# A change to a kernel

A Trainium2 kernel in raw Bass. Each change is traced through the code before it is run; then its result is given, and at the end why.

## The inputs

From the reference program:

~~~python
D_MODEL = 1024
BATCH = 1
SEQ = 512
DEPTH = 2
MLA_HEADS = 8
MLA_NOPE = 64
MLA_ROPE = 32
MLA_V = 64
Q_LORA = 256
KV_LORA = 256
DIFF_HEADS = 4
DIFF_D = 64
D_FF = 4 * D_MODEL
MLA_WIDTH = MLA_HEADS * MLA_V
DIFF_WIDTH = DIFF_HEADS * 2 * DIFF_D
D_MIX = MLA_WIDTH + DIFF_WIDTH
OFF_CQ = 0
OFF_CKV = OFF_CQ + Q_LORA
OFF_KR = OFF_CKV + KV_LORA
OFF_DQ = OFF_KR + MLA_ROPE
OFF_DK = OFF_DQ + DIFF_HEADS * 2 * DIFF_D
OFF_DV = OFF_DK + DIFF_HEADS * 2 * DIFF_D
P_IN = OFF_DV + DIFF_HEADS * 2 * DIFF_D
Q_BLOCK = 128
ROPE_THETA = 10000.0
EPS = 1e-6
SUBLN_EPS = 1e-5
kernel_name = "hybrid_mla_diffattn_alibi_encoder"
_drawn_inputs = setup_inputs
def setup_inputs(seed: int = 0) -> dict:
    key = jax.random.key(seed)
    ks = jax.random.split(key, 18)
    f32 = jnp.float32
    L = DEPTH
    def w(k, shape, fan_in):
        return jax.random.normal(k, shape, f32) * (fan_in ** -0.5)
    def gain(k, shape):
        return 1.0 + 0.01 * jax.random.normal(k, shape, f32)
    return {
        "x": jax.random.normal(ks[0], (BATCH, SEQ, D_MODEL), f32),
        "w_in": w(ks[1], (L, D_MODEL, P_IN), D_MODEL),
        "g_mix": gain(ks[2], (L, D_MODEL)),
        "g_q": gain(ks[3], (L, Q_LORA)),
        "g_kv": gain(ks[4], (L, KV_LORA)),
        "w_uq": w(ks[5], (L, Q_LORA, MLA_HEADS * (MLA_NOPE + MLA_ROPE)), Q_LORA),
        "w_ukv": w(ks[6], (L, KV_LORA, MLA_HEADS * (MLA_NOPE + MLA_V)), KV_LORA),
        "lam_q1": 0.1 * jax.random.normal(ks[7], (L, DIFF_D), f32),
        "lam_k1": 0.1 * jax.random.normal(ks[8], (L, DIFF_D), f32),
        "lam_q2": 0.1 * jax.random.normal(ks[9], (L, DIFF_D), f32),
        "lam_k2": 0.1 * jax.random.normal(ks[10], (L, DIFF_D), f32),
        "g_sub": gain(ks[11], (L, 2 * DIFF_D)),
        "w_out": w(ks[12], (L, D_MIX, D_MODEL), D_MIX),
        "g_mlp": gain(ks[13], (L, D_MODEL)),
        "w_up": w(ks[14], (L, D_MODEL, D_FF), D_MODEL),
        "w_down": w(ks[15], (L, D_FF, D_MODEL), D_FF),
        "g_final": gain(ks[16], (D_MODEL,)),
    }
def setup_inputs(seed=0):
    import zlib
    import numpy as np
    out = dict(_drawn_inputs(seed))
    spreads = {}
    factors = {'g_mix': 5.301,
     'g_q': 8.0,
     'g_kv': 8.0,
     'lam_q2': 4.606,
     'g_sub': 26.975,
     'g_mlp': 5.051,
     'g_final': 32.244}
    for name, (base, spread) in spreads.items():
        noise = np.random.default_rng([zlib.crc32(name.encode()), seed]).standard_normal(out[name].shape)
        drawn = base * np.exp(spread * noise) if base else spread * noise
        out[name] = __import__('jax').numpy.asarray(drawn.astype(out[name].dtype))
    for name, factor in factors.items():
        out[name] = (out[name] * factor).astype(out[name].dtype)
    return out
~~~

## The kernel

This version passes the check below. Parts that the changes do not touch are left out, as marked.

~~~python
import math
from contextlib import ExitStack
import concourse.bass as bass
from concourse import mybir
F32 = mybir.dt.float32
F32R = mybir.dt.float32r
ALU = mybir.AluOpType
ACT = mybir.ActivationFunctionType
AX_X = mybir.AxisListType.X
P = 128
SEQ, D_MODEL, DEPTH = 512, 1024, 2
KD = D_MODEL // P
TT = SEQ // P
MLA_HEADS, NOPE, ROPE, MLA_V = 8, 64, 32, 64
LORA = 256
KC = LORA // P
DIFF_HEADS, DIFF_D = 4, 64
D_FF = 4 * D_MODEL
QK = NOPE + ROPE
DIFF_W = DIFF_HEADS * 2 * DIFF_D
OFF_CQ, OFF_CKV, OFF_KR = 0, LORA, 2 * LORA
OFF_DQ = OFF_KR + ROPE
OFF_DK = OFF_DQ + DIFF_W
OFF_DV = OFF_DK + DIFF_W
P_IN = OFF_DV + DIFF_W
EPS, SUBLN_EPS = 1e-6, 1e-5
ROPE_THETA = 10000.0
FC = 4
CHUNKS = D_FF // (FC * P)
BLK = 1024
NEGD = SEQ + (TT - 1) * P
C_TABQ, C_TABK, C_NEGD = 0, SEQ, 2 * SEQ
C_SIGN = C_NEGD + NEGD
C_INIT = C_SIGN + DEPTH
C_GSC = C_INIT + DEPTH
C_W = C_GSC + DEPTH
G_MIX, G_MLP = 0, DEPTH * KD
G_FINAL = 2 * DEPTH * KD
G_Q = G_FINAL + KD
G_KV = G_Q + DEPTH * KC
G_SUB = G_KV + DEPTH * KC
G_ROWS = G_SUB + DEPTH
SLOPES = [2.0 ** (-8.0 * (h + 1) / DIFF_HEADS) for h in range(DIFF_HEADS)]
DSTEPS = DIFF_HEADS * TT
MSTEPS = MLA_HEADS * TT
STEPS = DSTEPS + MSTEPS
LATENT_USES = ["cq0", "cq1", "ckv0", "ckv1", "kr"]
HEAD_USES = [f"{d}{g}" for g in range(DIFF_HEADS) for d in ("dk", "dq")]
FIRST_USES = HEAD_USES[:3]
def fillers():
    fill = {n: [] for n in range(STEPS)}
    fill[0].append(("dq1", range(0, KD)))
    for g in range(2, DIFF_HEADS):
        n = TT * (g - 2) + 1
        for use in (f"dk{g}", f"dq{g}"):
            fill[n].append((use, range(0, KD // 2)))
            fill[n + 1].append((use, range(KD // 2, KD)))
            n += 2
    for tt in range(TT):
        fill[DSTEPS - 7 + tt].append((f"v{tt}", range(KC)))
    fill[DSTEPS - 3] += [("kp0", range(KC)), ("q0", range(KC))]
    fill[DSTEPS - 2] += [("q1", range(KC))]
    for hd in range(MLA_HEADS - 2):
        n = DSTEPS + 1 + TT * hd
        if hd % 2 == 0:
            fill[n + 2].append((f"kp{hd // 2 + 1}", range(KC)))
        fill[n].append((f"q{hd + 2}", range(KC)))
    for j, (a, b) in enumerate(OUTD_STEPS):
        fill[a].append((f"outd{j}", range(0, 2)))
        fill[b].append((f"outd{j}", range(2, TT)))
    return fill
OUTD_STEPS = [(23, 24), (27, 28), (31, 32), (35, 36), (39, 40), (41, 42), (43, 44), (45, 46)]
FILL = fillers()
def ended(n):
    if n not in FILL:
        return []
    return [u for u, part in FILL[n] if part[-1] == {"o": TT, "d": KD}.get(u[0], KC) - 1]
FILL_USES = [u for n in range(STEPS) for u in ended(n)]
LAST_Q = f"q{MLA_HEADS - 1}"
HALVES = list(range(KD // 2, KD)) + list(range(KD // 2))
OUTM_USES = [f"outm{j}" for j in HALVES]
def mlp_order():
    order = [("up", 0)]
    for c in range(CHUNKS):
        if c + 1 < CHUNKS:
            order.append(("up", c + 1))
        order.append(("down", c))
    return order
MLP_USES = [f"{kind}{c}_{i}" for kind, c in mlp_order() for i in range(FC if kind == "up" else KD)]
EARLY_USES = LATENT_USES + FIRST_USES + FILL_USES
USES = EARLY_USES + OUTM_USES + MLP_USES
USE = {u: k for k, u in enumerate(USES)}
BANK = {}
for names, banks in ((EARLY_USES, (0, 1)), (OUTM_USES + MLP_USES, (0, 1, 2, 3))):
    for k, u in enumerate(names):
        BANK[u] = banks[k % len(banks)]
NTH = {}
BANK_USES = [0] * 4
# ... lines 99 to 101 left out
MISC = ["mix_c", "mix_b", "q_c", "q_b", "kv_c", "kv_b"]
# ... lines 103 to 105 left out
MISC_AT = {m: k for k, m in enumerate(MISC)}
BLOCKS = [(u, 0) for u in LATENT_USES] + [("dv", b) for b in range(TT)] + [(u, 0) for u in HEAD_USES]
# ... lines 108 to 111 left out
BLOCK_AT = {b: k for k, b in enumerate(BLOCKS)}
NBLK = len(BLOCKS)
STAGES = 2
RING = 4
SLOTS = RING + 1
OUTD_AT, OUTM_AT = BLOCK_AT[("outd", 0)], BLOCK_AT[("outm", 2)]
SLOT = [b % RING if b < OUTD_AT else
# ... lines 119 to 121 left out
STAGE = [b % STAGES for b in range(NBLK)]
assert (NBLK - OUTM_AT) % RING == 0
assert SLOT[BLOCK_AT[("ukv", 0)]] == RING - 1
def previous(b, slots=SLOT):
    before = [a for a in range(b) if slots[a] == slots[b]]
    if before:
        return before[-1]
    return max(a for a in range(NBLK) if slots[a] == slots[b]) - NBLK
CHAIN = 3 + DSTEPS
def trunk(nc, x, w_in, g_mix, g_q, g_kv, w_uq, w_ukv, lam_q1, lam_k1, lam_q2, lam_k2,
          g_sub, w_out, g_mlp, w_up, w_down, g_final, cst, out):
    at_byte = [16512]
    def place(name, shape, dt, at=None):
        size = 4 * int(math.prod(shape[1:]))
        if at is None:
            at = at_byte[0]
            at_byte[0] += -(-size // 32) * 32
        return nc.alloc_sbuf_tensor_at(name, shape, dt, offset=at)
# ... lines 140 to 151 left out
    q_hi = place("q_hi", [P, 2, SEQ], F32R, region + 16 * kb)
    q_lo = place("q_lo", [P, 2, SEQ], F32R, region + 20 * kb)
# ... lines 154 to 173 left out
    tmp_y = place("tmp_y", [P, 2, SEQ], F32)
# ... lines 175 to 193 left out
    tabq = consts[:, C_TABQ:C_TABQ + SEQ]
    tabk = consts[:, C_TABK:C_TABK + SEQ]
    sign = consts[0:4, C_SIGN:C_SIGN + DEPTH]
    with ExitStack() as ctx:
        bank = [ctx.enter_context(nc.psum_tensor(f"bank{b}", [P, SEQ], F32)) for b in range(8)]
        MISC_BANK, SC_BANKS, TR_BANKS, DV_BANKS = bank[5], bank[2:5], bank[6:8], [bank[2], bank[3], bank[6], bank[7]]
        per_layer, counters = {}, []
        def counter(name, per):
            sem = ctx.enter_context(nc.semaphore(name))
            per_layer[id(sem)] = per
            counters.append(sem)
            return sem
        def once(name):
            return ctx.enter_context(nc.semaphore(name))
        stage_full = [once(f"stage_full{s}") for s in range(STAGES)]
        w_hi_made, w_lo_made = counter("w_hi_made", NBLK), counter("w_lo_made", NBLK)
        proj_done = counter("proj_done", len(USES))
# ... lines 211 to 213 left out
        sq_ready, ss_acc = counter("sq_ready", 2 * KD + 2 * KC), counter("ss_acc", 2 * KD + 2 * KC)
# ... lines 215 to 218 left out
        d_hi_made, d_lo_made = counter("d_hi_made", 2 * DIFF_HEADS), counter("d_lo_made", 2 * DIFF_HEADS)
        dv_done, dv_hi_made, dv_lo_made = (counter(n, TT) for n in ("dv_done", "dv_hi_made", "dv_lo_made"))
        v_hi_made, k_hi_made = counter("v_hi_made", TT), counter("k_hi_made", MLA_HEADS)
        qf_ready, q_hi_made, q_lo_made = (counter(n, MLA_HEADS) for n in ("qf_ready", "q_hi_made", "q_lo_made"))
# ... lines 223 to 228 left out
        o_hi_made, o_lo_made = counter("o_hi_made", KD), counter("o_lo_made", KD)
# ... lines 230 to 235 left out
        def val(sem, l, k):
            return (l + 1) * per_layer[id(sem)] + k
        def freed(use):
            return bank_free[BANK[use]]
        def read_out(l, use):
            return freed(use), val(freed(use), l, NTH[use] + 1)
        def taken(l, use):
            return freed(use), val(freed(use), l, NTH[use])
        def stream_ready(l, j):
            return read_out(l - 1, f"down{CHUNKS - 1}_{j}")
# ... lines 246 to 261 left out
        def staged(l, b):
            s = STAGE[b]
            return stage_full[s], (l * STAGE.count(s) + STAGE[:b].count(s) + 1) * 16
        def o_tile(n):
            if n < DIFF_HEADS:
                return dq_hi[:, n, :], dq_lo[:, n, :]
            return u_hi[:, n - DIFF_HEADS, :], u_low(n - DIFF_HEADS)
        def e_slot(t):
            return e_t[:, t, :] if t < 4 else e_x[:, t - 4, :]
        def u_low(k):
            return u_lo[:, (k + KD // 2) % KD, :]
        def layers(eng):
            return range(DEPTH)
        def cols(tile, base, l, per=1):
            return tile[:, bass.ds(l * per + base, 1)]
# ... lines 277 to 348 left out
            def power(l, m, k, dst):
                pool.wait_ge(misc_free, val(misc_free, l, m + 1))
                nc.gpsimd.tensor_tensor(dst[:, :], rc[:, :], mhalf[:, :], ALU.pow).then_inc(pow_done, 1)
# ... lines 352 to 360 left out
        def _(act):
# ... lines 362 to 371 left out
            def split(l, b):
                s, r = SLOT[b], STAGE[b]
                act.wait_ge(*staged(l, b))
                act.wait_ge(*block_used(l, previous(b)))
                hi, st, parts = block_parts(b)
                for d, f, n in parts:
                    last = nc.scalar.activation(hi(w_hi, s)[:, :, d:d + n], st(r)[:, :, f:f + n], ACT.Copy)
                last.then_inc(w_hi_made, 1)
            def square(l, n, src):
                act.wait_ge(ss_acc, val(ss_acc, l, n - 1))
                nc.scalar.activation(tmp_s[:, n % 2, :], src, ACT.Square).then_inc(sq_ready, 1)
            def exp_diff(l, e, i):
                act.wait_ge(sc_free, val(sc_free, l, e + 1))
                t = e % 6
                nc.scalar.activation(e_slot(t), e_slot(t), ACT.Exp, scale=-1.0, bias=nmx[:, t:t + 1],
                                     accum_out=rsum[:, t:t + 1]).then_inc(e_ready, 1)
            def t1(l, i):
                act.wait_ge(coef_ready, val(coef_ready, l, i + 1))
                t = 2 * (i % 3) + 1
                nc.scalar.activation(e_slot(t), e_slot(t), ACT.Copy, scale=coefs[:, t:t + 1]).then_inc(t1_ready, 1)
            def normalise(l, i):
                act.wait_ge(coef_ready, val(coef_ready, l, DSTEPS + i + 1))
                nc.scalar.activation(e_t[:, i % 4, :], e_t[:, i % 4, :], ACT.Copy, scale=coefs[:, i % 4:i % 4 + 1]
                                     ).then_inc(p_ready, 1)
            def exp_mla(l, i):
                act.wait_ge(mx_ready, val(mx_ready, l, i + 1))
                act.wait_ge(tr_done, val(tr_done, l, DSTEPS + i - 3))
                if i < 4:
                    act.wait_ge(tr_done, val(tr_done, l, DSTEPS))
                e = 2 * DSTEPS + i
                nc.scalar.activation(e_t[:, i % 4, :], SC_BANKS[e % 3][:, :], ACT.Exp, bias=nmx[:, i % 4:i % 4 + 1],
                                     accum_out=rsum[:, i % 4:i % 4 + 1]).then_inc(sc_free, 1)
            def hi_pt(l, n):
                act.wait_ge(tr_done, val(tr_done, l, n + 1))
                if n % TT == 0:
                    g = n // TT
                    act.wait_ge(misc_done, val(misc_done, l, MISC_AT[f"pv{g - 1}"] + 1 if g else 0))
                q = n % TT
                nc.scalar.activation(pt_hi[:, :, q * P:(q + 1) * P], TR_BANKS[n % 2].rearrange("p (k c) -> p k c", k=TT),
                                     ACT.Copy).then_inc(pt_hi_made, 1)
            def gen(l, use):
                if use[0] == "d":
                    i = HEAD_USES.index(use)
                    act.wait_ge(*read_out(l, use))
                    nc.scalar.activation((dq_hi if i % 2 else dk_hi)[:, i // 2, :], tmp_y[:, i % 2, :], ACT.Copy
                                         ).then_inc(d_hi_made, 1)
                    split(l, BLOCK_AT[(use, 0)] + RING)
                elif use[0] == "v":
                    tt = int(use[1:])
                    act.wait_ge(proj_done, val(proj_done, l, USE[use] + 1))
                    nc.scalar.activation(v_pack[:, tt, :, 0, :], bank[BANK[use]].rearrange("p (h c) -> p h c", h=MLA_HEADS),
                                         ACT.Copy).then_inc(v_hi_made, 1)
                elif use[0] == "k":
                    j = int(use[2:])
                    act.wait_ge(proj_done, val(proj_done, l, USE[use] + 1))
                    act.wait_ge(sc_done, val(sc_done, l, 2 * DSTEPS + max(0, TT * (2 * j - 2))))
                    if j == 1:
                        act.wait_ge(misc_done, val(misc_done, l, MISC_AT[f"pv{DIFF_HEADS - 1}"] + 1))
                    for p in range(2):
                        nc.scalar.activation(k_pack[0:NOPE, 2 * (j % 2) + p, 0, :],
                                             bank[BANK[use]][p * NOPE:(p + 1) * NOPE, :], ACT.Copy
                                             ).then_inc(k_hi_made, 1)
                elif use[0] == "q":
                    hd = int(use[1:])
                    act.wait_ge(qf_ready, val(qf_ready, l, hd + 1))
                    act.wait_ge(sc_done, val(sc_done, l, 2 * DSTEPS + max(0, TT * (hd - 1))))
                    nc.scalar.activation(q_hi[0:QK, hd % 2, :], tmp_y[0:QK, 0, :], ACT.Copy).then_inc(q_hi_made, 1)
            def pv_out(l, g):
                act.wait_ge(misc_done, val(misc_done, l, MISC_AT[f"pv{g}"] + 1))
                if g < DIFF_HEADS:
                    act.wait_ge(o_lo_made, val(o_lo_made, l, g))
                    nc.scalar.activation(tmp_s[:, 0, :], MISC_BANK[:, :], ACT.Copy)
                    nc.scalar.activation(tmp_s[:, 1, :], MISC_BANK[:, :], ACT.Square).then_inc(misc_free, 1)
                else:
                    act.wait_ge(misc_free, val(misc_free, l, MISC_AT[f"pv{g}"]))
                    nc.scalar.activation(tmp_s[0:MLA_V, 1, :], MISC_BANK[MLA_V:P, :], ACT.Copy).then_inc(o_half, 1)
            def o_split(l, n, t):
                if n < DIFF_HEADS:
                    act.wait_ge(misc_free, val(misc_free, l, MISC_AT[f"sub{n}_b"] + 1))
                else:
                    act.wait_ge(misc_free, val(misc_free, l, MISC_AT[f"pv{2 * n - DIFF_HEADS + 1}"] + 1))
                nc.scalar.activation(t[0], tmp_s[:, 0, :], ACT.Copy).then_inc(o_hi_made, 1)
# ... lines 454 to 456 left out
            for l in layers(act):
# ... lines 458 to 464 left out
                for k, use in enumerate(LATENT_USES):
# ... lines 466 to 470 left out
                    else:
                        act.wait_ge(*read_out(l, use))
                        square(l, KD + k, e_t[:, k, :])
                for b in range(TT):
# ... lines 475 to 519 left out
                for k, j in enumerate(HALVES):
                    if k % 2:
                        split(l, OUTM_AT + k // 2 + RING)
                    act.wait_ge(*read_out(l, f"outm{j}"))
                    square(l, KD + 2 * KC + k, h[:, j, :])
                    if k < KD // 2:
# ... lines 526 to 533 left out
                for kind, c in mlp_order():
                    for i in range(FC):
# ... lines 536 to 540 left out
                        if kind == "up":
                            act.wait_ge(hid_f, val(hid_f, l, f + 1))
                            if i == 0:
                                if c >= 2:
                                    act.wait_ge(proj_done, val(proj_done, l, USE[f"down{c - 2}_{KD - 1}"] + 1))
                            nc.scalar.activation(hid_hi[:, c % 2, i, :], tmp_y[:, 1, :], ACT.Copy).then_inc(hid_hi_made, 1)
                            f += 1
            for j in range(KD):
# ... lines 549 to 551 left out
        def _(dve):
            chain = [0]
            def link(l, ins):
                chain[0] += 1
                ins.then_inc(chain_done, 1)
                dve.wait_ge(chain_done, val(chain_done, l, chain[0]))
            def split(l, b):
                s, r = SLOT[b], STAGE[b]
                dve.wait_ge(w_hi_made, val(w_hi_made, l, b + 1))
                if BLOCKS[b][0] == "kr":
                    dve.wait_ge(*block_used(l, previous(b)))
                hi, st, parts = block_parts(b)
                for d, f, n in parts:
                    dst = (hi(w_hi, s)[:, :, 2 * ROPE + d:2 * ROPE + d + n] if BLOCKS[b][0] == "kr"
                           else hi(w_lo, s)[:, :, d:d + n])
                    last = nc.vector.tensor_tensor(dst, st(r)[:, :, f:f + n],
                                                   hi(w_hi, s)[:, :, d:d + n].bitcast(F32), ALU.subtract)
                last.then_inc(w_lo_made, 1)
            def add_square(l, n, first):
                dve.wait_ge(sq_ready, val(sq_ready, l, n + 1))
                if first:
                    nc.vector.tensor_copy(ss[:, :], tmp_s[:, n % 2, :]).then_inc(ss_acc, 1)
                else:
                    dve.wait_ge(ss_acc, val(ss_acc, l, n))
                    nc.vector.tensor_tensor(ss[:, :], ss[:, :], tmp_s[:, n % 2, :], ALU.add).then_inc(ss_acc, 1)
            def stat_col(l, m, count, eps):
                dve.wait_ge(misc_done, val(misc_done, l, m + 1))
                nc.vector.tensor_scalar(rc[:, :], MISC_BANK[:, 0:TT], 1.0 / count, eps, ALU.mult, ALU.add
                                        ).then_inc(misc_free, 1)
            def stat_diag(l, k, src):
                dve.wait_ge(pow_done, val(pow_done, l, k + 1))
                for tt in range(TT):
                    last = nc.vector.tensor_scalar(diag[:, tt, :], ident[:, :], src[:, tt:tt + 1], None, ALU.mult)
                last.then_inc(diag_ready, 1)
            def stat_row(l, m, dst):
                dve.wait_ge(misc_done, val(misc_done, l, m + 1))
                nc.vector.tensor_copy(dst, MISC_BANK[:, :]).then_inc(misc_free, 1)
                dve.wait_ge(misc_free, val(misc_free, l, m + 1))
            def ttr(l, e):
                i, m = divmod(e, 2)
                hd, qt = divmod(i, TT)
                dve.wait_ge(sc_done, val(sc_done, l, e + 1))
                dve.wait_ge(tr_done, val(tr_done, l, i - 2 if i >= 3 else 0))
                off = C_NEGD + (TT - 1 - qt) * P
                nc.vector.tensor_tensor_reduce(e_slot(e % 6), SC_BANKS[e % 3][:, :], consts[:, off:off + SEQ],
                                               -SLOPES[hd], 3.0e38, ALU.add, ALU.min, nmx[:, e % 6:e % 6 + 1]
                                               ).then_inc(sc_free, 1)
            def coef(l, i):
                t = 2 * (i % 3)
                dve.wait_ge(e_ready, val(e_ready, l, 2 * i + 2))
                link(l, nc.vector.reciprocal(coefs[:, t:t + 2], rsum[:, t:t + 2]))
                nc.vector.tensor_scalar(coefs[:, t + 1:t + 2], coefs[:, t + 1:t + 2], cols(lam_b, 0, l), None, ALU.mult
                                        ).then_inc(coef_ready, 1)
            def weights(l, i):
                t = 2 * (i % 3)
                dve.wait_ge(t1_ready, val(t1_ready, l, i + 1))
                nc.vector.scalar_tensor_tensor(out=e_slot(t), in0=e_slot(t), scalar=coefs[:, t:t + 1],
                                               in1=e_slot(t + 1), op0=ALU.mult, op1=ALU.subtract
                                               ).then_inc(w_ready, 1)
            def row_max(l, i):
                e = 2 * DSTEPS + i
                dve.wait_ge(sc_done, val(sc_done, l, e + 1))
                nc.vector.tensor_reduce(nmx[:, i % 4:i % 4 + 1], SC_BANKS[e % 3][:, :], AX_X, ALU.max, negate=True
                                        ).then_inc(mx_ready, 1)
            def inverse_sum(l, i):
                dve.wait_ge(sc_free, val(sc_free, l, 2 * DSTEPS + i + 1))
                nc.vector.reciprocal(coefs[:, i % 4:i % 4 + 1], rsum[:, i % 4:i % 4 + 1]).then_inc(coef_ready, 1)
            def lo_pt(l, n):
                q = n % TT
                dve.wait_ge(pt_hi_made, val(pt_hi_made, l, n + 1))
                piece = lambda t: t[:, :, q * P:(q + 1) * P]
                nc.vector.tensor_tensor(piece(pt_lo), TR_BANKS[n % 2].rearrange("p (k c) -> p k c", k=TT),
                                        piece(pt_hi).bitcast(F32), ALU.subtract).then_inc(pt_lo_made, 1)
            def gen(l, use):
                b = bank[BANK[use]]
                dve.wait_ge(proj_done, val(proj_done, l, USE[use] + 1))
                if use[0] == "d":
                    i = HEAD_USES.index(use)
                    if i % 2 == 0:
                        nc.vector.tensor_tensor(tmp_y[:, 0, :], b[:, :], rb[:, :], ALU.mult).then_inc(freed(use), 1)
                    else:
                        c = DIFF_D ** -0.5 / SLOPES[i // 2]
                        nc.vector.scalar_tensor_tensor(out=tmp_y[:, 1, :], in0=b[:, :], scalar=c, in1=rb[:, :],
                                                       op0=ALU.mult, op1=ALU.mult).then_inc(freed(use), 1)
                    dst, hi = (dq_lo, dq_hi) if i % 2 else (dk_lo, dk_hi)
                    dve.wait_ge(d_hi_made, val(d_hi_made, l, i + 1))
                    nc.vector.tensor_tensor(dst[:, i // 2, :], tmp_y[:, i % 2, :], hi[:, i // 2, :].bitcast(F32),
                                            ALU.subtract).then_inc(d_lo_made, 1)
                    split(l, BLOCK_AT[(use, 0)] + RING)
                elif use[0] == "o":
                    j = int(use[4:])
                    dve.wait_ge(sq_ready, val(sq_ready, l, j + 1))
                    nc.vector.tensor_tensor(h[:, j, :], h[:, j, :], b[:, :], ALU.add).then_inc(freed(use), 1)
                elif use[0] == "v":
                    tt = int(use[1:])
                    dve.wait_ge(v_hi_made, val(v_hi_made, l, tt + 1))
                    nc.vector.tensor_tensor(v_pack[:, tt, :, 1, :], b.rearrange("p (h c) -> p h c", h=MLA_HEADS),
                                            v_pack[:, tt, :, 0, :].bitcast(F32), ALU.subtract).then_inc(freed(use), 1)
                elif use[0] == "k":
                    j = int(use[2:])
                    for p in range(2):
                        dve.wait_ge(k_hi_made, val(k_hi_made, l, 2 * j + p + 1))
                        s = 2 * (j % 2) + p
                        last = nc.vector.tensor_tensor(k_pack[0:NOPE, s, 1, :], b[p * NOPE:(p + 1) * NOPE, :],
                                                       k_pack[0:NOPE, s, 0, :].bitcast(F32), ALU.subtract)
                    last.then_inc(freed(use), 1)
                else:
                    hd = int(use[1:])
                    nc.vector.tensor_tensor(tmp_y[0:QK, 0, :], b[0:QK, :], tabq[0:QK, :], ALU.mult)
                    nc.vector.tensor_tensor(tmp_y[NOPE:QK, 1, :], b[QK:P, :], tabq[QK:P, :], ALU.mult
                                            ).then_inc(freed(use), 1)
                    dve.wait_ge(*read_out(l, use))
                    nc.vector.tensor_tensor(tmp_y[NOPE:QK, 0, :], tmp_y[NOPE:QK, 0, :], tmp_y[NOPE:QK, 1, :], ALU.add
                                            ).then_inc(qf_ready, 1)
            def gen_q_low(l, hd):
                dve.wait_ge(q_hi_made, val(q_hi_made, l, hd + 1))
                nc.vector.tensor_tensor(q_lo[0:QK, hd % 2, :], tmp_y[0:QK, 0, :], q_hi[0:QK, hd % 2, :].bitcast(F32),
                                        ALU.subtract).then_inc(q_lo_made, 1)
            def o_low(l, n, t):
                dve.wait_ge(o_hi_made, val(o_hi_made, l, n + 1))
                nc.vector.tensor_tensor(t[1], tmp_s[:, 0, :], t[0].bitcast(F32), ALU.subtract
                                        ).then_inc(o_lo_made, 1)
            def pv_out(l, g):
                hd = g - DIFF_HEADS
                p = (hd % 2) * MLA_V
                dve.wait_ge(o_half, val(o_half, l, hd + 1))
                nc.vector.tensor_tensor(tmp_s[p:p + MLA_V, 0, :], MISC_BANK[0:MLA_V, :], tmp_s[0:MLA_V, 1, :], ALU.add
                                        ).then_inc(misc_free, 1)
            def stream_low(l, k, j):
                dve.wait_ge(u_hi_made, val(u_hi_made, l, KD + k + 1))
                nc.vector.scalar_tensor_tensor(out=u_low(j), in0=h[:, j, :], scalar=cols(g_cols, G_MLP + j, l, KD),
                                               in1=u_hi[:, j, :].bitcast(F32), op0=ALU.mult, op1=ALU.subtract
                                               ).then_inc(u_lo_made, 1)
            for j in range(KD):
                dve.wait_ge(xt_done, j + 1)
                nc.vector.tensor_copy(h[:, j, :], bank[j % 4][:, :]).then_inc(bank_free[j % 4], 1)
                if j == 0:
                    dve.wait_ge(gt_done, 1)
                    nc.vector.tensor_copy(g_cols[:, :], bank[6][:, 0:G_ROWS]).then_inc(gt_copied, 1)
            dve.wait_ge(g_in, 160)
            nc.vector.tensor_tensor_reduce(lam_r[:, 0, :], lam_r[:, 0, :], lam_r[:, 1, :], 1.0, 0.0, ALU.mult, ALU.add,
# ... lines 693 to 696 left out
            dve.wait_ge(lam_e, 2)
            nc.vector.tensor_scalar(lam_s[:, 2:2 + DEPTH], sign, lam_s[:, 1:2], None, ALU.mult).then_inc(lam_m, 1)
            dve.wait_ge(lam_m, 2)
            nc.vector.tensor_tensor(lam_b[:, :], bank[7][:, 0:DEPTH], consts[:, C_INIT:C_INIT + DEPTH], ALU.add
# ... lines 701 to 704 left out
            for l in layers(dve):
# ... lines 706 to 715 left out
                for k, use in enumerate(LATENT_USES):
                    b = bank[BANK[use]]
                    dve.wait_ge(proj_done, val(proj_done, l, USE[use] + 1))
                    if use != "kr":
                        nc.vector.tensor_tensor(e_t[:, k, :], b[:, :], rb[:, :], ALU.mult).then_inc(freed(use), 1)
                        if use == "cq1":
                            add_square(l, KD, True)
                            add_square(l, KD + 1, False)
                    else:
                        link(l, nc.vector.tensor_tensor(ck[0:2 * ROPE, :], tabk[0:2 * ROPE, :], rb[0:2 * ROPE, :], ALU.mult))
                        dve.wait_ge(kr_half, val(kr_half, l, 1))
                        nc.vector.tensor_tensor(krf[0:2 * ROPE, :], b[0:2 * ROPE, :], krf[0:2 * ROPE, :], ALU.add
                                                ).then_inc(freed(use), 1)
                        dve.wait_ge(*read_out(l, use))
                        link(l, nc.vector.tensor_tensor(krf[0:2 * ROPE, :], krf[0:2 * ROPE, :], ck[0:2 * ROPE, :], ALU.mult))
                        link(l, nc.vector.tensor_copy(ck[0:ROPE, :], krf[ROPE:2 * ROPE, :]))
# ... lines 732 to 739 left out
                for b in range(TT):
                    if b == 0:
                        stat_row(l, MISC_AT["q_b"], rb_c[:, :])
                        for t in range(KC):
                            nc.vector.scalar_tensor_tensor(out=e_t[:, t, :], in0=e_t[:, t, :],
                                                           scalar=cols(g_cols, G_Q + t, l, KC), in1=rb_c[:, :],
                                                           op0=ALU.mult, op1=ALU.mult).then_inc(c_ready, 1)
                    if b == 1:
                        stat_col(l, MISC_AT["kv_c"], LORA, EPS)
                        stat_diag(l, 2, rs)
                    if b == 2:
                        stat_row(l, MISC_AT["kv_b"], rb_c[:, :])
                        for t in range(KC, 2 * KC):
                            nc.vector.scalar_tensor_tensor(out=e_t[:, t, :], in0=e_t[:, t, :],
                                                           scalar=cols(g_cols, G_KV + t - KC, l, KC), in1=rb_c[:, :],
                                                           op0=ALU.mult, op1=ALU.mult).then_inc(c_ready, 1)
                    split(l, BLOCK_AT[("dv", b)] + RING)
                    if b in (1, 2):
                        for t in (0, 1) if b == 1 else (2, 3):
                            dve.wait_ge(c_hi_made, val(c_hi_made, l, t + 1))
                            nc.vector.tensor_tensor(c_lo[:, t, :], e_t[:, t, :], c_hi[:, t, :].bitcast(F32), ALU.subtract
                                                    ).then_inc(c_lo_made, 1)
                for tt in range(TT):
                    dve.wait_ge(dv_hi_made, val(dv_hi_made, l, tt + 1))
                    nc.vector.scalar_tensor_tensor(out=dv_lo[:, tt, :], in0=DV_BANKS[tt][:, :], scalar=rs_mix[:, tt:tt + 1],
                                                   in1=dv_hi[:, tt, :].bitcast(F32), op0=ALU.mult, op1=ALU.subtract
                                                   ).then_inc(dv_lo_made, 1)
                for use in FIRST_USES:
                    gen(l, use)
                for n in range(STEPS + 5):
                    if 0 < n <= DSTEPS:
                        coef(l, n - 1)
                    if n < DSTEPS:
                        ttr(l, 2 * n)
                        ttr(l, 2 * n + 1)
                    elif n == DSTEPS:
                        weights(l, n - 1)
                        row_max(l, 0)
                    elif n <= STEPS:
# ... lines 779 to 781 left out
                    g, r = divmod(n - 8, TT)
                    if r == 0 and 0 <= g < DIFF_HEADS:
                        stat_col(l, MISC_AT[f"sub{g}_c"], 2 * DIFF_D, SUBLN_EPS)
                    if r == 0 and DIFF_HEADS <= g < DIFF_HEADS + MLA_HEADS - 1:
                        pv_out(l, g)
                    if 0 < n < DSTEPS:
                        weights(l, n - 1)
                    if 3 <= n < STEPS + 3:
                        lo_pt(l, n - 3)
                    if n in (DSTEPS - 2, DSTEPS + 3):
                        for p in (0, 1) if n == DSTEPS - 2 else (2, 3):
                            dve.wait_ge(krb_hi_made, val(krb_hi_made, l, p + 1))
                            nc.vector.tensor_tensor(k_pack[NOPE:QK, p, 1, :], krf[NOPE:QK, :],
                                                    k_pack[NOPE:QK, p, 0, :].bitcast(F32), ALU.subtract
                                                    ).then_inc(krb_lo_made, 1)
                    for use in ended(n - 1):
                        gen(l, use)
                        if use[0] == "q":
                            gen_q_low(l, int(use[1:]))
                    if r == 0 and 0 <= g < DIFF_HEADS:
                        stat_diag(l, 3 + g, rs)
                    if r == 2 and 0 <= g < DIFF_HEADS:
                        dve.wait_ge(misc_done, val(misc_done, l, MISC_AT[f"sub{g}_b"] + 1))
                        nc.vector.scalar_tensor_tensor(out=tmp_s[:, 0, :], in0=tmp_s[:, 0, :], scalar=cols(gsl, 0, l),
                                                       in1=MISC_BANK[:, :], op0=ALU.mult, op1=ALU.mult
                                                       ).then_inc(misc_free, 1)
                        o_low(l, g, o_tile(g))
                    if r == 1 and g >= DIFF_HEADS and (g - DIFF_HEADS) % 2 == 1 and g < DIFF_HEADS + MLA_HEADS - 1:
                        hd = g - DIFF_HEADS
                        o_low(l, DIFF_HEADS + hd // 2, o_tile(DIFF_HEADS + hd // 2))
                    if n in OUT_SPLITS:
                        split(l, OUT_SPLITS[n])
                pv_out(l, DIFF_HEADS + MLA_HEADS - 1)
                o_low(l, KD - 1, o_tile(KD - 1))
                for k, j in enumerate(HALVES):
                    use = f"outm{j}"
                    dve.wait_ge(proj_done, val(proj_done, l, USE[use] + 1))
                    nc.vector.tensor_tensor(h[:, j, :], h[:, j, :], bank[BANK[use]][:, :], ALU.add).then_inc(freed(use), 1)
                    if k % 2:
                        split(l, OUTM_AT + k // 2 + RING)
                    add_square(l, KD + 2 * KC + k, k == 0)
                    if k < KD // 2:
                        dve.wait_ge(*read_out(l, use))
                        stream_low(l, k, j)
                for k, j in list(enumerate(HALVES))[KD // 2:]:
# ... lines 827 to 832 left out
                for kind, c in mlp_order():
                    for i in range(FC):
                        if kind == "up":
                            use = f"up{c}_{i}"
                            dve.wait_ge(proj_done, val(proj_done, l, USE[use] + 1))
                            nc.vector.tensor_tensor(tmp_y[:, 0, :], bank[BANK[use]][:, :], rb[:, :], ALU.mult
                                                    ).then_inc(freed(use), 1)
                            dve.wait_ge(*read_out(l, use))
                            nc.vector.scalar_tensor_tensor(out=tmp_y[:, 1, :], in0=tmp_y[:, 0, :], scalar=0.0,
                                                           in1=tmp_y[:, 0, :], op0=ALU.max, op1=ALU.mult
                                                           ).then_inc(hid_f, 1)
                            f += 1
                        else:
                            for j in (2 * i, 2 * i + 1):
                                use = f"down{c}_{j}"
                                dve.wait_ge(proj_done, val(proj_done, l, USE[use] + 1))
                                nc.vector.tensor_tensor(h[:, j, :], h[:, j, :], bank[BANK[use]][:, :], ALU.add
                                                        ).then_inc(freed(use), 1)
                        if b + RING < NBLK:
                            split(l, b + RING)
# ... lines 853 to 855 left out
                        if kind == "up":
                            dve.wait_ge(hid_hi_made, val(hid_hi_made, l, f))
                            nc.vector.tensor_tensor(hid_lo[:, c % 2, i, :], tmp_y[:, 1, :], hid_hi[:, c % 2, i, :].bitcast(F32),
                                                    ALU.subtract).then_inc(hid_lo_made, 1)
                assert chain[0] == CHAIN, chain[0]
            for j in range(KD):
# ... lines 862 to 865 left out
            for j in range(KD):
                if j >= 2:
                    dve.wait_ge(yt_done, j - 1)
                nc.vector.scalar_tensor_tensor(out=tmp_y[:, j % 2, :], in0=h[:, j, :],
                                               scalar=g_cols[:, G_FINAL + j:G_FINAL + j + 1],
                                               in1=rb[:, :], op0=ALU.mult, op1=ALU.mult).then_inc(y_ready, 1)
                if j:
                    dve.wait_ge(yt_done, j)
# ... lines 874 to 879 left out
        def _(pe):
            def three(acc, terms, first, last):
                for t, ((a_hi, a_lo), (b_hi, b_lo)) in enumerate(terms):
                    for m, (a, b) in enumerate(((a_hi, b_hi), (a_hi, b_lo), (a_lo, b_hi))):
                        mm = nc.tensor.matmul(acc, a, b, start=first and t == 0 and m == 0,
                                              stop=last and t == len(terms) - 1 and m == 2)
                return mm
            def wtile(s, k, w=P):
                return w_hi[:, s, k * w:(k + 1) * w], w_lo[:, s, k * w:(k + 1) * w]
            def u(k):
                return u_hi[:, k, :], u_low(k)
            def stat_c(l, m, src=None):
                pe.wait_ge(misc_free, val(misc_free, l, m))
                for tt in range(TT):
                    mm = nc.tensor.matmul(MISC_BANK[:, tt:tt + 1], (ss[:, tt * P:(tt + 1) * P] if src is None
                                                                   else src[:, tt * P:(tt + 1) * P]),
                                          ones[:, 0:1], start=True, stop=True)
                mm.then_inc(misc_done, 1)
            def stat_b(l, m, k):
                pe.wait_ge(diag_ready, val(diag_ready, l, k + 1))
                pe.wait_ge(misc_free, val(misc_free, l, m))
                nc.tensor.matmul(MISC_BANK[:, :], ones[:, :], diag.rearrange("p t c -> p (t c)"), start=True, stop=True
                                 ).then_inc(misc_done, 1)
            def scores(l, n):
                if n < DSTEPS:
                    hd, qt = divmod(n, TT)
                    if qt == 0:
                        pe.wait_ge(d_lo_made, val(d_lo_made, l, 2 * hd + 2))
                    for m in range(2):
                        e = 2 * n + m
# ... lines 910 to 914 left out
                else:
                    hd, qt = divmod(n - DSTEPS, TT)
                    e = 2 * DSTEPS + n - DSTEPS
                    if qt == 0:
                        pe.wait_ge(q_lo_made, val(q_lo_made, l, hd + 1))
                        pe.wait_ge(krb_lo_made, val(krb_lo_made, l, 2 if hd < 2 else 4))
                        pe.wait_ge(*read_out(l, f"kp{hd // 2}"))
                    pe.wait_ge(sc_free, val(sc_free, l, e - 2))
                    b = hd % 2
                    three(SC_BANKS[e % 3][:, :],
                          [((q_hi[0:QK, b, qt * P:(qt + 1) * P], q_lo[0:QK, b, qt * P:(qt + 1) * P]),
                            (k_pack[0:QK, hd % 4, 0, :], k_pack[0:QK, hd % 4, 1, :]))], True, True).then_inc(sc_done, 1)
            def turn(l, n):
                t = 2 * (n % 3) if n < DSTEPS else (n - DSTEPS) % 4
                if n < DSTEPS:
                    pe.wait_ge(w_ready, val(w_ready, l, n + 1))
                else:
                    pe.wait_ge(p_ready, val(p_ready, l, n - DSTEPS + 1))
                pe.wait_ge(pt_lo_made, val(pt_lo_made, l, n - 1))
                for kt in range(TT):
                    mm = nc.tensor.transpose(TR_BANKS[n % 2][:, kt * P:(kt + 1) * P], e_slot(t)[:, kt * P:(kt + 1) * P],
                                             ident[:, :])
                mm.then_inc(tr_done, 1)
            def values(l, g):
# ... lines 939 to 947 left out
                if hd == 0:
                    for tt in range(TT):
                        pe.wait_ge(*read_out(l, f"v{tt}"))
                for kt in range(TT):
                    for pt in (pt_hi, pt_lo):
# ... lines 953 to 955 left out
            def block_ready(l, b):
                return (w_hi_made, val(w_hi_made, l, b + 1)), (w_lo_made, val(w_lo_made, l, b + 1))
            def head_sum(l, use, part):
                high, low = block_ready(l, BLOCK_AT[(use, 0)])
                pe.wait_ge(*high)
                pe.wait_ge(*low)
                pe.wait_ge(*taken(l, use))
                for t in part:
                    mm = three(bank[BANK[use]][:, :], [(wtile(SLOT[BLOCK_AT[(use, 0)]], t), u(t))], t == 0, t == KD - 1)
                if part[-1] == KD - 1:
                    mm.then_inc(proj_done, 1)
            def out_sum(l, use, part):
# ... lines 968 to 973 left out
                for t in part:
                    n = t if name == "outd" else DIFF_HEADS + t
                    pe.wait_ge(o_lo_made, val(o_lo_made, l, n + 1))
                    w = tuple(x[:, s, t * 256 + (j % 2) * P:t * 256 + (j % 2 + 1) * P] for x in (w_hi, w_lo))
                    mm = three(bank[BANK[use]][:, :], [(w, o_tile(n))], t == 0, t == TT - 1)
# ... lines 979 to 1002 left out
            pe.wait_ge(g_in, 160)
            nc.tensor.transpose(bank[6][:, 0:G_ROWS], g_rows[0:G_ROWS, :], ident[0:G_ROWS, 0:G_ROWS]).then_inc(gt_done, 1)
            for j in range(KD):
                pe.wait_ge(x_in, 32)
# ... lines 1007 to 1146 left out
OUT_SPLITS = dict(zip((19, 30, 37, 39, 41, 43, 45, 48), range(OUTD_AT, OUTM_AT + TT)))
_INS = ["x", "w_in", "g_mix", "g_q", "g_kv", "w_uq", "w_ukv", "lam_q1", "lam_k1", "lam_q2", "lam_k2",
# ... lines 1149 to 1169 left out
def kernel(**inputs):
# ... lines 1171 to 1175 left out
    for name in _INS:
        a = np.ascontiguousarray(inputs[name])
        arrays[f"in_{name}"] = a
        args.append(nc.dram_tensor(f"in_{name}", a.shape, mybir.dt.from_np(a.dtype), kind="ExternalInput").ap())
    c = shape_constants(np)
    arrays["in_cst"] = c
    args.append(nc.dram_tensor("in_cst", c.shape, F32, kind="ExternalInput").ap())
    args.append(nc.dram_tensor("out_0", (1, SEQ, D_MODEL), F32, kind="ExternalOutput").ap())
# ... lines 1184 to 1187 left out
~~~

## The check

Each version is built for the chip and then run in the instruction-level simulator with its race detector on. The run must end, and the outputs must be finite and agree with the reference within bounds. A version can fail by a data race, a semaphore race, a deadlock, NaN or inf, wrong values, a read of memory that it has not written, or a refusal by the build. The simulator fills memory that was never written with NaN and refuses most reads of bytes that still belong to an earlier tile.

## Change 1, to the kernel above

~~~diff
--- before.py
+++ after.py
@@ -46,18 +46,17 @@
 STEPS = DSTEPS + MSTEPS
 LATENT_USES = ["cq0", "cq1", "ckv0", "ckv1", "kr"]
 HEAD_USES = [f"{d}{g}" for g in range(DIFF_HEADS) for d in ("dk", "dq")]
-FIRST_USES = HEAD_USES[:3]
+FIRST_USES = HEAD_USES[:4]
 def fillers():
     fill = {n: [] for n in range(STEPS)}
-    fill[0].append(("dq1", range(0, KD)))
     for g in range(2, DIFF_HEADS):
-        n = TT * (g - 2) + 1
+        n = TT * (g - 2)
         for use in (f"dk{g}", f"dq{g}"):
             fill[n].append((use, range(0, KD // 2)))
             fill[n + 1].append((use, range(KD // 2, KD)))
             n += 2
     for tt in range(TT):
-        fill[DSTEPS - 7 + tt].append((f"v{tt}", range(KC)))
+        fill[DSTEPS - 8 + tt].append((f"v{tt}", range(KC)))
     fill[DSTEPS - 3] += [("kp0", range(KC)), ("q0", range(KC))]
     fill[DSTEPS - 2] += [("q1", range(KC))]
     for hd in range(MLA_HEADS - 2):
@@ -633,15 +632,26 @@
                         c = DIFF_D ** -0.5 / SLOPES[i // 2]
                         nc.vector.scalar_tensor_tensor(out=tmp_y[:, 1, :], in0=b[:, :], scalar=c, in1=rb[:, :],
                                                        op0=ALU.mult, op1=ALU.mult).then_inc(freed(use), 1)
+                elif use[0] == "o":
+                    j = int(use[4:])
+                    dve.wait_ge(sq_ready, val(sq_ready, l, j + 1))
+                    nc.vector.tensor_tensor(h[:, j, :], h[:, j, :], b[:, :], ALU.add).then_inc(freed(use), 1)
+                elif use[0] == "q":
+                    nc.vector.tensor_tensor(tmp_y[0:QK, 0, :], b[0:QK, :], tabq[0:QK, :], ALU.mult)
+                    nc.vector.tensor_tensor(tmp_y[NOPE:QK, 1, :], b[QK:P, :], tabq[QK:P, :], ALU.mult
+                                            ).then_inc(freed(use), 1)
+                    dve.wait_ge(*read_out(l, use))
+                    nc.vector.tensor_tensor(tmp_y[NOPE:QK, 0, :], tmp_y[NOPE:QK, 0, :], tmp_y[NOPE:QK, 1, :], ALU.add
+                                            ).then_inc(qf_ready, 1)
+            def gen_low(l, use):
+                b = bank[BANK[use]]
+                if use[0] == "d":
+                    i = HEAD_USES.index(use)
                     dst, hi = (dq_lo, dq_hi) if i % 2 else (dk_lo, dk_hi)
                     dve.wait_ge(d_hi_made, val(d_hi_made, l, i + 1))
                     nc.vector.tensor_tensor(dst[:, i // 2, :], tmp_y[:, i % 2, :], hi[:, i // 2, :].bitcast(F32),
                                             ALU.subtract).then_inc(d_lo_made, 1)
                     split(l, BLOCK_AT[(use, 0)] + RING)
-                elif use[0] == "o":
-                    j = int(use[4:])
-                    dve.wait_ge(sq_ready, val(sq_ready, l, j + 1))
-                    nc.vector.tensor_tensor(h[:, j, :], h[:, j, :], b[:, :], ALU.add).then_inc(freed(use), 1)
                 elif use[0] == "v":
                     tt = int(use[1:])
                     dve.wait_ge(v_hi_made, val(v_hi_made, l, tt + 1))
@@ -655,18 +665,11 @@
                         last = nc.vector.tensor_tensor(k_pack[0:NOPE, s, 1, :], b[p * NOPE:(p + 1) * NOPE, :],
                                                        k_pack[0:NOPE, s, 0, :].bitcast(F32), ALU.subtract)
                     last.then_inc(freed(use), 1)
-                else:
+                elif use[0] == "q":
                     hd = int(use[1:])
-                    nc.vector.tensor_tensor(tmp_y[0:QK, 0, :], b[0:QK, :], tabq[0:QK, :], ALU.mult)
-                    nc.vector.tensor_tensor(tmp_y[NOPE:QK, 1, :], b[QK:P, :], tabq[QK:P, :], ALU.mult
-                                            ).then_inc(freed(use), 1)
-                    dve.wait_ge(*read_out(l, use))
-                    nc.vector.tensor_tensor(tmp_y[NOPE:QK, 0, :], tmp_y[NOPE:QK, 0, :], tmp_y[NOPE:QK, 1, :], ALU.add
-                                            ).then_inc(qf_ready, 1)
-            def gen_q_low(l, hd):
-                dve.wait_ge(q_hi_made, val(q_hi_made, l, hd + 1))
-                nc.vector.tensor_tensor(q_lo[0:QK, hd % 2, :], tmp_y[0:QK, 0, :], q_hi[0:QK, hd % 2, :].bitcast(F32),
-                                        ALU.subtract).then_inc(q_lo_made, 1)
+                    dve.wait_ge(q_hi_made, val(q_hi_made, l, hd + 1))
+                    nc.vector.tensor_tensor(q_lo[0:QK, hd % 2, :], tmp_y[0:QK, 0, :], q_hi[0:QK, hd % 2, :].bitcast(F32),
+                                            ALU.subtract).then_inc(q_lo_made, 1)
             def o_low(l, n, t):
                 dve.wait_ge(o_hi_made, val(o_hi_made, l, n + 1))
                 nc.vector.tensor_tensor(t[1], tmp_s[:, 0, :], t[0].bitcast(F32), ALU.subtract
@@ -766,6 +769,7 @@
                                                    ).then_inc(dv_lo_made, 1)
                 for use in FIRST_USES:
                     gen(l, use)
+                    gen_low(l, use)
                 for n in range(STEPS + 5):
                     if 0 < n <= DSTEPS:
                         coef(l, n - 1)
@@ -788,16 +792,16 @@
                         weights(l, n - 1)
                     if 3 <= n < STEPS + 3:
                         lo_pt(l, n - 3)
-                    if n in (DSTEPS - 2, DSTEPS + 3):
-                        for p in (0, 1) if n == DSTEPS - 2 else (2, 3):
+                    for use in ended(n - 2):
+                        gen_low(l, use)
+                    if n in (DSTEPS - 1, DSTEPS + 4):
+                        for p in (0, 1) if n == DSTEPS - 1 else (2, 3):
                             dve.wait_ge(krb_hi_made, val(krb_hi_made, l, p + 1))
                             nc.vector.tensor_tensor(k_pack[NOPE:QK, p, 1, :], krf[NOPE:QK, :],
                                                     k_pack[NOPE:QK, p, 0, :].bitcast(F32), ALU.subtract
                                                     ).then_inc(krb_lo_made, 1)
                     for use in ended(n - 1):
                         gen(l, use)
-                        if use[0] == "q":
-                            gen_q_low(l, int(use[1:]))
                     if r == 0 and 0 <= g < DIFF_HEADS:
                         stat_diag(l, 3 + g, rs)
                     if r == 2 and 0 <= g < DIFF_HEADS:
@@ -805,12 +809,13 @@
                         nc.vector.scalar_tensor_tensor(out=tmp_s[:, 0, :], in0=tmp_s[:, 0, :], scalar=cols(gsl, 0, l),
                                                        in1=MISC_BANK[:, :], op0=ALU.mult, op1=ALU.mult
                                                        ).then_inc(misc_free, 1)
+                    if r == 3 and 0 <= g < DIFF_HEADS:
                         o_low(l, g, o_tile(g))
                     if r == 1 and g >= DIFF_HEADS and (g - DIFF_HEADS) % 2 == 1 and g < DIFF_HEADS + MLA_HEADS - 1:
                         hd = g - DIFF_HEADS
                         o_low(l, DIFF_HEADS + hd // 2, o_tile(DIFF_HEADS + hd // 2))
-                    if n in OUT_SPLITS:
-                        split(l, OUT_SPLITS[n])
+                    if n - 1 in OUT_SPLITS:
+                        split(l, OUT_SPLITS[n - 1])
                 pv_out(l, DIFF_HEADS + MLA_HEADS - 1)
                 o_low(l, KD - 1, o_tile(KD - 1))
                 for k, j in enumerate(HALVES):
~~~

### Trace

1. The hunks, in order.
   - `FIRST_USES` grows to four uses. `fill[0]` loses dq1. The dk2..dq3 and v fillers start one step earlier, while kp0, q0 and q1 stay at DSTEPS-3 and DSTEPS-2.
   - DVE `gen` keeps the multiply or add that reads the bank for d, o and q. A new `gen_low` takes the low-part subtractions for d, v, k and q. It touches tmp_y, dk_lo/dq_lo, v_pack, k_pack, q_lo, `freed(use)` for v and k, and `w_lo_made`.
   - The `gen_q_low` body becomes the q arm of `gen_low`.
   - The prologue calls both functions for each first use.
   - In the step loop, `gen_low` runs on `ended(n - 2)` before the krb pieces. Those move to steps 15 and 20 and touch k_pack and `krb_lo_made`.
   - `o_low` moves to r == 3, and the OUT_SPLITS splits run one step later.

2. Numbers: DSTEPS = 16, MSTEPS = 32, STEPS = 48, TT = 4, KD = 8. The new fillers are dk2 at 0-1, dq2 at 2-3, dk3 at 4-5, dq3 at 6-7, v0..v3 at 8..11, kp0 and q0 at 13, q1 at 14, q2 at 17 and kp1 at 19. The order of `EARLY_USES` is unchanged: five latents, eight heads (5..12), v0..v3 (13..16), kp0 17, q0 18, q1 19, q2 20. Banks alternate by index, so v0, v2, kp0 and q1 use bank 1, while v1, v3, q0 and q2 use bank 0.

3. Does the delayed low read meet an overwritten tmp_y? dk2 ends at 1, so gen runs at 2 and low at 3. dq2 ends at 3, so gen runs at 4 and low at 5. For the q uses, q0 gen is at DVE step 14 and q0 low at step 15, ahead of gen of q1 in the same step, because `for use in ended(n - 2)` stands above `for use in ended(n - 1)`. The low read first waits `q_hi_made`, so ACT has finished reading tmp_y as well. On d uses `d_hi_made` gives the same order. The prologue pairs gen with low at once. This closes.

4. Do gen and gen_low cover every use? v and k fall through `gen` after the `proj_done` wait. Their arms in `gen_low` wait `v_hi_made` and `k_hi_made`, and ACT increments those only after its own `proj_done` wait. The o uses have no arm in `gen_low` and need none. Their bank is read and freed in `gen`. Bodies and increment counts match the old ones.

5. Weights: `split(BLOCK_AT[(use, 0)] + RING)` sits in `gen_low`, in the same use order, so `w_lo_made` counts the same blocks. dk2 in filler 0 needs the split made by dk0, which the prologue issues. OUT_SPLITS 19 becomes 20 against outd0 at filler 23. 30 becomes 31 against outd2 at filler 31, so that filler waits for the end of DVE step 31. That step needs scores(31) (its row_max call is left out, inferred), and steps 7 and 8 bear on the order. 48 becomes 49, inside range(53).

6. o_low: `o_low(3)` runs at n = 8 + 12 + 3 = 23. The next writer of `tmp_s[:, 0, :]` is DVE `pv_out(4)` at 24, later on the same engine. For heads 1..3 ACT's `pv_out` waits `o_lo_made` at g. outd0's second part at filler 24 waits `o_lo_made` 4, made at DVE step 23. This closes.

7. Bank releases are the remaining place. v and k free their bank in low, so the release moves from step end+1 to step end+2, and `head_sum` shows fillers waiting on `taken(l, use)`, while the corresponding kp/v/q filler lines are left out. `taken` requires the previous use of the same bank to be freed.
   - v0 ends 8, freed at DVE 10; v2 takes bank 1 at filler 10.
   - v1 ends 9, freed at 11; v3 takes bank 0 at filler 11.
   - v2 ends 10, freed at 12; kp0 at filler 13.
   - v3 ends 11, freed at 13; q0 at filler 13.
   - kp0 ends 13, freed at 15; q1 takes bank 1 at filler 14.
   - kp2 (index 25) ends 27, freed at 29; q5 (27) at filler 29. kp3 (30) ends 35, freed at 37; q7 (32) at filler 37.

   Only kp0 to q1 has the release in a later DVE step than the filler that needs it. In the kernel before the change, DVE step 14 freed it.

8. What stands before that release on DVE? Step 15 first runs `coef(l, 14)`, then `ttr(l, 30)` and `ttr(l, 31)`, which wait `sc_done` at 31 and 32, the two matmul groups of `scores(l, 15)`. Then come weights(14) and lo_pt(12). Only after those does `gen_low(kp0)` issue the subtraction with `last.then_inc(freed(use), 1)`. So q1's matmuls at filler 14 need scores(15) to have been issued on PE first. PE is one in-order stream for matmuls, per the Trainium skill's TensorE page: MATMULs start and complete in program order, and only LDWEIGHTS is pulled ahead. A wait in front of q1 therefore holds a scores(15) placed behind it.

9. Is scores(15) ahead of filler 14? The PE step loop is left out. The passing code bounds it: filler 14 waited for DVE step 14, which needs scores(14), so scores(n) precedes filler(n). Whether scores(n+1) also does is not printed. `ttr` waits `tr_done` i - 2 and `lo_pt` trails by three, which fits PE issuing scores(n), filler(n), then a turn about two steps behind. The moved v fillers meet "released no later than the filler's own step" with equality (10/10, 11/11, 13/13), the bound needed when scores are not issued ahead. A scores(n+1) issued early would also need `ttr(2n)` first, for its second map on three banks.

10. Under that order the cycle is complete in layer 0: PE at q1 waits for `freed(kp0)`; DVE waits for `sc_done` 31 in `ttr(l, 30)`; scores(15) stands behind q1 on PE. No other instruction increments bank 1's semaphore in between, since q0 uses bank 0 and the krb pieces increment only `krb_lo_made`. The only escape is a PE loop that issues scores one step ahead.

11. Remaining place: scores(16) waits `q_lo_made` 1, `krb_lo_made` 2 and the kp0 release, all now from DVE step 15, which needs nothing from scores(16). This closes by itself.

12. Weighing: data order on tmp_y, tmp_s and the weight slots holds through the quoted waits. The kp0 release at step 15 against q1 at filler 14 is the first fault met. It repeats on every schedule if scores(15) follows filler 14, and its one uncertainty is the unprinted PE loop. The forecast is a deadlock in the first layer.

Verdict before the run: it deadlocks (chance of passing: 27 in 100).

### Result

The version failed with a data race.

~~~text
RaceCondition: Single-core race (core 0)
WRITE(tmp_y_79) without proper synchronization with prior op READ(tmp_y_79) which is DVE instruction #261, but this WRITE is only synchronized with DVE instructions through #260.
Prior Instruction I-3195 : DVE TensorTensor wait:S[q_hi_made]>=9 out=[dt.float32r@q_lo_60_set:[[1024, 96], [1, 512]]] in=[dt.float32@tmp_y_79_set:[[1024, 96], [1, 512]], dt.float32@q_hi_59_set:[[1024, 96], [1, 512]]] op=AluOpType.subtract  update:S[q_lo_made]++1
Current Instruction I-3201 : DVE TensorTensor wait:S[proj_done]>=161 out=[dt.float32@tmp_y_79_set:[[1024, 96], [1, 512]]] in=[dt.float32@bank1_set:[[512, 96], [1, 512]], dt.float32@consts_82_set:[[1926, 96], [1, 512]]] op=AluOpType.mult 
~~~

## Trying a fix

Both instructions are DVE's, in layer 0. The prior one, #261, waits `q_hi_made` >= 9 (8 + 1): the q0 subtraction in `gen_low` reads `tmp_y[0:QK, 0, :]`. The current one waits `proj_done` >= 161 (141 + 20): q1's first multiply in `gen` overwrites it. Step 15 runs `gen_low` on `ended(13)`, kp0 then q0, the krb pieces, then `gen` on `ended(14)`, q1. q1's matmul waits for the kp0 release, evidently #260, so `proj_done` proves nothing later. Before, `gen_q_low` ran in step 14 and the `link` in step 15's `coef` stood between. The added `ended(n - 2)` loop set it off. `gen` must wait for `q_lo_made` at `hd`. Moving `o_low` to r == 3 likely leaves the same gap before DVE `pv_out(4)`, so that function needs an `o_lo_made` wait.

~~~diff
--- before.py
+++ after.py
@@ -638,4 +638,5 @@
                     nc.vector.tensor_tensor(h[:, j, :], h[:, j, :], b[:, :], ALU.add).then_inc(freed(use), 1)
                 elif use[0] == "q":
+                    dve.wait_ge(q_lo_made, val(q_lo_made, l, int(use[1:])))
                     nc.vector.tensor_tensor(tmp_y[0:QK, 0, :], b[0:QK, :], tabq[0:QK, :], ALU.mult)
                     nc.vector.tensor_tensor(tmp_y[NOPE:QK, 1, :], b[QK:P, :], tabq[QK:P, :], ALU.mult
@@ -679,4 +680,5 @@
                 p = (hd % 2) * MLA_V
                 dve.wait_ge(o_half, val(o_half, l, hd + 1))
+                dve.wait_ge(o_lo_made, val(o_lo_made, l, DIFF_HEADS + hd // 2))
                 nc.vector.tensor_tensor(tmp_s[p:p + MLA_V, 0, :], MISC_BANK[0:MLA_V, :], tmp_s[0:MLA_V, 1, :], ALU.add
                                         ).then_inc(misc_free, 1)
~~~

For q1 the new wait counts #261 itself, so the read has ended before the write. Each awaited increment stands earlier on DVE: `hd` low parts before `gen` of that head, and `DIFF_HEADS + hd // 2` before each `pv_out`. Neither wait can block, provided the left-out seeding serves these counters like the others. Reaching q1's multiply also rules out the forecast deadlock there. A later race behind the moved steps remains the main risk. Chance of passing: 82 in 100.

The patched version passed the check.

The passing run confirms that waiting for q0's `q_lo_made` increment closes the reported pair, and that neither added wait blocks in the simulator; the patched version was not run on a chip. The first wait orders that pair. It stands before `gen` of every q use, and gives up only the freedom of each to start before the previous q use's low part has ended. The `o_lo_made` wait rests on left-out lines and no run tested it alone, so its need is not proven. The d uses passed without an added wait.

## Why change 1 failed

The rule that decides the case is the message's: DVE queue order does not count as completion. A write over bytes that an earlier DVE instruction read needs a wait that proves that read, or a later DVE instruction, complete, or an explicit drain between the two. In the passing kernel the self-wait of `link` gave that proof before q1's write.

On a chip this is likely checker only. The Trainium skill's VectorE page reports stale same-engine read-after-write and says one intervening op removes it. Here a read precedes a write, with two ops between. The page does not measure that case, and it was not run.

The trace in hindsight. Step 3 went wrong. It found the right pair and closed it because `for use in ended(n - 2)` "stands above `for use in ended(n - 1)`". Program order on DVE was taken for completion. The `q_hi_made` wait it cited covers ACT's read, not DVE's. The printed `link` helper, which waits for its own DVE increment, and the absence of a DVE wait on `q_lo_made` in the printed lines would have shown the gap. Its line that `d_hi_made` gives the same order on d uses is short of a reason too, but the patched version passed with no wait added there. Step 6 closed the tmp_s reuse on "later on the same engine", which is not enough either; whether left-out waits cover that reuse no run shows. Step 12 repeated both when it said that data order on tmp_y and tmp_s holds through the quoted waits.

Steps 9, 10 and 12 built a deadlock on step 8, whose account of what precedes the release is right. The failing run refutes the deadlock: q1's write had passed its `proj_done` wait, so q1's matmuls ended after kp0's release, which stands behind `ttr(l, 31)` on DVE. Hence scores(15) did precede filler 14. Step 9 treated an equality as evidence of the opposite order. The patched version keeps the same fillers and the same release, and has no deadlock.

To carry over. When a deferred read of a scratch tile moves past the self-wait that used to follow it, look for a semaphore wait that covers that read before the next write on the same engine. DVE queue order alone does not satisfy this race detector.
